# A change to a kernel

A Trainium2 kernel in Tile. Each change is traced through the code before it is run; then its result is given, and at the end why.

## The inputs

From the reference program:

~~~python
D_MODEL = 1024
BATCH = 1
SEQ = 1024
DEPTH = 1
GM_WIDTH = D_MODEL
GM_GROUPS = 8
GM_GROUP_DIM = GM_WIDTH // GM_GROUPS
GM_CHUNK = 128
SSM_D_INNER = 2 * D_MODEL
SSM_HEAD_DIM = 64
SSM_HEADS = SSM_D_INNER // SSM_HEAD_DIM
SSM_GROUPS = 8
SSM_HEADS_PER_GROUP = SSM_HEADS // SSM_GROUPS
SSM_STATE = 128
SSM_CONV = 4
SSM_CHUNK = 128
SSM_CONV_DIM = SSM_D_INNER + 2 * SSM_GROUPS * SSM_STATE
N_BRANCH = 2
SPLITS = (
    GM_WIDTH,
    2 * GM_WIDTH,
    3 * GM_WIDTH,
    3 * GM_WIDTH + SSM_D_INNER,
    3 * GM_WIDTH + SSM_D_INNER + SSM_CONV_DIM,
    3 * GM_WIDTH + SSM_D_INNER + SSM_CONV_DIM + SSM_HEADS,
    3 * GM_WIDTH + SSM_D_INNER + SSM_CONV_DIM + SSM_HEADS + D_MODEL,
)
N_IN = 3 * GM_WIDTH + SSM_D_INNER + SSM_CONV_DIM + SSM_HEADS + N_BRANCH * D_MODEL
EPS = 1e-6
kernel_name = "hybrid_gmlp_ssd_gated_merge"
_drawn_inputs = setup_inputs
def setup_inputs(seed: int = 0) -> dict:
    key = jax.random.key(seed)
    ks = jax.random.split(key, 24)
    nrm = jax.random.normal
    L, D = DEPTH, D_MODEL
    dt0 = jnp.exp(jax.random.uniform(ks[10], (L, SSM_HEADS), minval=np.log(1e-3), maxval=np.log(1e-1)))
    return {
        "x": nrm(ks[0], (BATCH, SEQ, D), jnp.float32),
        "c": nrm(ks[1], (BATCH, D), jnp.float32),
        "ada_w": nrm(ks[2], (L, D, 3 * D), jnp.float32) * D ** -0.5,
        "ada_b": 0.01 * nrm(ks[3], (L, 3 * D), jnp.float32),
        "norm_w": 1.0 + 0.1 * nrm(ks[4], (L, D), jnp.float32),
        "w_in": nrm(ks[5], (L, D, N_IN), jnp.float32) * D ** -0.5,
        "gm_ln_w": 1.0 + 0.1 * nrm(ks[6], (L, GM_WIDTH), jnp.float32),
        "gm_ln_b": 0.01 * nrm(ks[7], (L, GM_WIDTH), jnp.float32),
        "gm_ws": nrm(ks[8], (L, GM_GROUPS, GM_CHUNK, GM_CHUNK), jnp.float32) * GM_CHUNK ** -0.5,
        "gm_bs": 1.0 + 0.1 * nrm(ks[9], (L, GM_GROUPS, GM_CHUNK), jnp.float32),
        "conv_w": nrm(ks[11], (L, SSM_CONV, SSM_CONV_DIM), jnp.float32) * SSM_CONV ** -0.5,
        "conv_b": 0.01 * nrm(ks[12], (L, SSM_CONV_DIM), jnp.float32),
        "dt_bias": dt0 + jnp.log(-jnp.expm1(-dt0)),
        "a_log": jnp.log(jax.random.uniform(ks[13], (L, SSM_HEADS), minval=1.0, maxval=16.0)),
        "d_skip": 1.0 + 0.1 * nrm(ks[14], (L, SSM_HEADS), jnp.float32),
        "ssm_norm_w": 1.0 + 0.1 * nrm(ks[15], (L, SSM_D_INNER), jnp.float32),
        "w_proj_a": nrm(ks[16], (L, GM_WIDTH, D), jnp.float32) * GM_WIDTH ** -0.5,
        "w_proj_b": nrm(ks[17], (L, SSM_D_INNER, D), jnp.float32) * SSM_D_INNER ** -0.5,
        "w_out": nrm(ks[18], (L, D, D), jnp.float32) * D ** -0.5,
        "final_norm_w": 1.0 + 0.1 * nrm(ks[19], (D,), jnp.float32),
    }
def setup_inputs(seed=0):
    import zlib
    import numpy as np
    out = dict(_drawn_inputs(seed))
    spreads = {}
    factors = {'ada_b': 5.493,
     'gm_ln_w': 3.422,
     'gm_ln_b': 39.527,
     'conv_b': 24.003,
     'd_skip': 20.294,
     'gm_bs': 2.72}
    for name, (base, spread) in spreads.items():
        noise = np.random.default_rng([zlib.crc32(name.encode()), seed]).standard_normal(out[name].shape)
        drawn = base * np.exp(spread * noise) if base else spread * noise
        out[name] = __import__('jax').numpy.asarray(drawn.astype(out[name].dtype))
    for name, factor in factors.items():
        out[name] = (out[name] * factor).astype(out[name].dtype)
    return out
~~~

## The kernel

This version passes the check below. Parts that the changes do not touch are left out, as marked.

~~~python
from contextlib import ExitStack
import concourse.bass as bass
import concourse.tile as tile
from concourse import mybir
from concourse._compat import with_exitstack
from concourse.masks import make_identity
F32 = mybir.dt.float32
F32R = mybir.dt.float32r
I32 = mybir.dt.int32
AF = mybir.ActivationFunctionType
ALU = mybir.AluOpType
PSUM = bass.MemoryType.PSUM
DRAM = bass.MemoryType.DRAM
P = 128
D = 1024
S = 1024
KT = D // P
NCH = S // P
NG = 8
# ... lines 20 to 35 left out
):
    nc = tc.nc
    V, A, G, PE = nc.vector, nc.scalar, nc.gpsimd, nc.tensor
# ... lines 39 to 45 left out
    acs_d = dt_([NG, 4, HPG, 256], "acs_d")
    rs_d = [dt_([1, S], f"rs_d{g}") for g in range(NG)]
    v_d = dt_([NG, P, NCH * P], "v_d")
    ya_d = [dt_([P, S], f"ya_d{g}") for g in range(NG)]
    mt_d = [dt_([P, S], f"mt_d{g}") for g in range(NG)]
    yb_d = [dt_([P, S], f"yb_d{n}") for n in range(2 * NG)]
# ... lines 52 to 55 left out
    s_d = [dt_([P, 4, 6, 256], f"s_d{g}") for g in range(NG)]
# ... lines 57 to 59 left out
    pin = tc.keep_in_program_order
    def mm(acc, l, r, first=True, last=True):
        pin(PE.matmul(acc, l, r, start=first, stop=last))
# ... lines 63 to 72 left out
    ones = cst([P, P], "ones")
    G.memset(ones, 1.0)
    tri = cst([P, P], "tri")
    G.affine_select(out=tri, in_=ones, compare_op=ALU.is_ge, fill=0.0, base=0,
# ... lines 77 to 79 left out
    def rsqrt(dst, v, tmp):
        V.tensor_scalar(dst.bitcast(I32), v.bitcast(I32), -0.5, float(0x5F3759DF),
                        op0=ALU.mult, op1=ALU.add)
        for _ in range(3):
            V.tensor_mul(tmp, dst, dst)
            V.scalar_tensor_tensor(tmp, tmp, -0.5, v, op0=ALU.mult, op1=ALU.mult)
            V.scalar_tensor_tensor(dst, tmp, 1.5, dst, op0=ALU.add, op1=ALU.mult)
# ... lines 87 to 91 left out
    dskt = cst([P, 16], "dskt")
# ... lines 93 to 98 left out
    ssq = cst([P, NG * NCH], "ssq")
# ... lines 100 to 104 left out
    hpool = tc.tile_pool(name="hpool", bufs=1, reuse_waits="tile")
    hp = hpool.__enter__()
    BN = ("b11", "t1", "t2", "b22", "t3", "b21", "t4")
    bop = {}
    for nm in BN:
        bop[nm] = [[hp.tile([P, 512], F32R, name=f"{nm}{v}{k}", tag=f"{nm}{v}{k}") for k in range(4)] for v in "hl"]
# ... lines 111 to 127 left out
    with tc.tile_pool(name="p0", bufs=1, reuse_waits="tile") as p0:
# ... lines 129 to 150 left out
        at = 0
# ... lines 152 to 181 left out
        at = 0
# ... lines 183 to 186 left out
        def warm(n):
            for _ in range(n):
                mm(accs[2][1][:, 0:P], ident, ones)
# ... lines 190 to 194 left out
        pin(V.scalar_tensor_tensor(sc, sc, 1.0, par[:, 0:8], op0=ALU.add, op1=ALU.mult))
        pin(V.tensor_scalar_mul(sc, sc, 0.5))
        pin(V.tensor_copy(scz[:, :, 0:1], sc.unsqueeze(2)))
        def matvec(n):
            pms[n] = pm = ax(f"pm{n}")
            for i in range(KT):
                q = i % 4
                mm(pm[32 * q : 32 * q + 32, 0:256], scz[:, i, :], aw[n][:, i].rearrange("p j c -> p (j c)"),
# ... lines 203 to 206 left out
        def modulation(n):
            k, pm, row = KS[n], pms[n], mds[n]
            for j in range(2):
                mm(pm[:, 256 + j : 257 + j], row[:, j * P : (j + 1) * P], ones[:, 0:1])
            md = p0.tile([P, 2], F32, name=f"md{n}", tag="md", bufs=3)
            pin(V.tensor_add(md[:, 0:1], pm[:, 256:257], par[:, 16 + k : 17 + k]))
            pin(V.scalar_tensor_tensor(md[:, 1:2], pm[:, 257:258], par[:, 24 + k : 25 + k], par[:, 8 + k : 9 + k],
                                       op0=ALU.add, op1=ALU.mult))
            mds[n] = md
        def transposes(n, h):
            k = KS[n]
            px = pxs[n, h] if n + h == 0 else ax(f"px{n}_{h}", "px")
# ... lines 219 to 221 left out
        def rows_of_h(n, h):
# ... lines 223 to 235 left out
            else:
                pin(V.tensor_scalar(hf, px, md[:, 1:2], md[:, 0:1], op0=ALU.mult, op1=ALU.add))
# ... lines 238 to 259 left out
        def last_sums(step):
            b11, b12, b21, b22 = hfs[3, 0], hfs[3, 1], hfs.get((7, 0)), hfs.get((7, 1))
            if step == 0:
                V.tensor_sub(b11, b12, b11)
            elif step == 1:
# ... lines 265 to 269 left out
        def first_products(n):
            raw, wh, wl = wk[n]
            for h in halves(n):
                hh, hl = hhs[n, h]
                for lw, r in ((wh, hh), (wl, hh), (wh, hl)):
                    for i, c0 in enumerate((0, 32, 160)):
                        mm(accs[i][h], lw[:, c0 : c0 + P], r, n == 0 and lw is wh and r is hh,
                           n == KT - 1 and r is hl)
# ... lines 278 to 283 left out
        def square(t):
            pin(A.activation(junk, xt[t], AF.Square, accum_out=sq0[:, t : t + 1]))
        def factors(b):
            bs = slice(4 * b, 4 * b + 4)
            pin(V.tensor_scalar(sq0[:, bs], sq0[:, bs], 1.0 / D, EPS, op0=ALU.mult, op1=ALU.add))
            pin(G.tensor_tensor(rs[:, bs], sq0[:, bs], nhalf[:, bs], op=ALU.pow))
        def normed(t, half, eng):
            part = xt[t][:, half * 512 : (half + 1) * 512]
            if eng is A:
# ... lines 293 to 330 left out
        def small_parameters():
# ... lines 332 to 336 left out
            for hh in range(2):
                part = slice(hh * HD, (hh + 1) * HD)
                pin(V.tensor_copy(dskt[part, :], dsk.rearrange("p (i h) -> p i h", h=2)[part, :, hh]))
# ... lines 340 to 346 left out
        for n in range(KT):
            todo = prepare(n + 1) if n + 1 < KT else {}
            for at, _ in enumerate(first_products(n), 1):
# ... lines 350 to 372 left out
    def first_gate(i):
# ... lines 374 to 376 left out
        later(1 + i, store, th_d[(i - 1) * P : i * P, :], sg)
    def first_dt():
# ... lines 379 to 381 left out
        later(2, store, dt_d, dtt)
    def bank(name):
        if pairs_done:
            pairs_done.append(name)
            if len(pairs_done) % 4 == 2:
                return psum.tile([P, 512], F32, name=name, tag="px", bufs=2)
        return psum.tile([P, 512], F32, name=name, tag="bk", bufs=6)
    tasks = []
    slot = [0]
    def later(delay, f, *a):
        tasks.append((slot[0] + delay, f, a))
# ... lines 393 to 398 left out
    def wt(name, tag, bufs, dt=F32R):
        return (wsp if tag == "ws" else wp).tile([P, 512], dt, name=name, tag=tag, bufs=bufs)
    def pair_weights(name, c1, c2, pinned=False, parts_later=False):
        a = {}
        for nm, col, k0 in (("11", c1, 0), ("21", c2, 0), ("22", c2, 4), ("12", c1, 4)):
# ... lines 404 to 406 left out
        s1, s2, s4 = (wt(f"s{i}{name}", "ws", 8, F32) for i in (1, 2, 4))
        s3 = a["21"]
        parts = {"p1": a["11"], "p5": s1, "p6": s2, "p3": s4, "p2": a["12"], "p7": s3, "p4": a["22"]}
        ops = {}
        def parts_of(*nms):
            for nm in nms:
                if nm not in ops:
                    ops[nm] = wt(f"{nm}{name}h", "wh", 8), wt(f"{nm}{name}l", "wl", 8)
                (hi, lo), t, keep = ops[nm], parts[nm], pin if pinned or parts_later else lambda i: i
                keep(A.copy(hi, t))
                keep(V.tensor_sub(lo, t, f32(hi)))
        if pinned:
            for nm in parts:
                ops[nm] = wt(f"{nm}{name}h", "wh", 8), wt(f"{nm}{name}l", "wl", 8)
            parts_of("p1")
# ... lines 422 to 424 left out
            pin(V.tensor_sub(s2, s1, a["11"]))
# ... lines 426 to 429 left out
            def stage(n):
                if n == 0:
                    pin(V.tensor_sub(s4, a["12"], s2))
# ... lines 433 to 437 left out
                elif n == 2:
# ... lines 439 to 441 left out
                    seconds.extend(pair_weights(*todo[1][:3], parts_later=True))
                elif n == 3:
                    seconds[1]("p1")
# ... lines 445 to 449 left out
        else:
            V.tensor_add(s1, s3, a["22"])
            V.tensor_sub(s2, s1, a["11"])
            V.tensor_sub(s4, a["12"], s2)
# ... lines 454 to 456 left out
            parts_of("p1", "p5", "p6", "p3", "p2", "p7", "p4")
        return ops
    def product(ps, l, bn, first=True):
        (lh, ll), (rh, rl) = l, bop[bn]
        for n, (lw, r) in enumerate(((lh, rh), (lh, rl), (ll, rh))):
# ... lines 462 to 466 left out
    def pair(name, ops, done1, done2, after=None, whole=False):
        keep = pin if name in first_c1 and not p2r else lambda i: i
        after = after or (lambda n: None)
        def out(f, *a):
            with tc.high_priority():
                keep(f(*a))
        def p2():
            pz = bank(f"z{name}")
            product(pz, ops["p2"], "b21")
            out(V.tensor_add, c1[:, 0:512], c1[:, 0:512], pz)
        px = psum.tile([P, 512], F32, name=f"x{name}", tag="px", bufs=2)
        product(px, ops["p1"], "b11")
        c1 = first_c1.pop(name) if name in first_c1 else wide(f"c1{name}")
        out(A.copy, c1[:, 0:512], px)
        after(0)
        py = bank(f"y{name}")
# ... lines 483 to 487 left out
        if pending:
            pending.pop()()
# ... lines 490 to 517 left out
    bst = gx.tile([P, NCH, NG, 6], F32, name="bst", tag="bst")
    mv = gx.tile([P, NCH, 2], F32, name="mv", tag="mv")
    vr = gx.tile([P, 3, NCH], F32, name="vr", tag="vr")
    def dt_part1():
# ... lines 522 to 525 left out
        later(2, dt_part1a, dtt, sm1, sm2)
    def dt_part1a(dtt, sm1, sm2):
# ... lines 528 to 532 left out
        pt = bank("pdtt")
        for ch in range(NCH):
            tp(pt[:, ch * NH : (ch + 1) * NH], dtt[:, ch * P : (ch + 1) * P], ident[0:NH, 0:NH])
        V.tensor_tensor(v3(dtr), v3(pt[:, 0:n]), bc(dtb), op=ALU.add)
        V.scalar_tensor_tensor(e, dtr, -1.0, dtr, op0=ALU.mult, op1=ALU.max)
        A.activation(e, e, AF.Exp, scale=-1.0)
        later(2, dt_part1b, e, q, pl, dtr, dth, adt)
    def dt_part1b(e, q, pl, dtr, dth, adt):
# ... lines 541 to 545 left out
        later(2, dt_part1c, e, q, pl, dtr, dth, adt, (17, 15, 13, 11))
    def dt_part1c(e, q, pl, dtr, dth, adt, ms):
        for m in ms:
            V.scalar_tensor_tensor(pl, pl, 1.0 / m, q, op0=ALU.add, op1=ALU.mult)
        if ms[-1] == 11:
            later(2, dt_part1c, e, q, pl, dtr, dth, adt, (9, 7, 5, 3))
        else:
            later(2, dt_part1d, e, pl, dtr, dth, adt)
    def dt_part1d(e, pl, dtr, dth, adt):
        v3 = lambda t: t.rearrange("p (a b) -> p a b", a=NCH)
        bc = lambda t: t.unsqueeze(1).to_broadcast([P, NCH, NH])
        V.scalar_tensor_tensor(pl, pl, 1.0, e, op0=ALU.add, op1=ALU.mult)
        V.tensor_scalar(dtr, dtr, 0.0, 0.5, op0=ALU.max, op1=ALU.mult)
# ... lines 559 to 563 left out
        later(8, dt_part2, dth, adt)
    def dt_part2(dth, adt):
        n = NCH * NH
        pa = bank("pacs")
        mm(pa[:, 0:n], tri, adt)
        mm(pa[:, n : 2 * n], ones, adt)
# ... lines 570 to 574 left out
        later(3, dt_part3)
    def dt_part3():
        act = wide("act")[0:NH, :]
        for q in range(2):
            pt = bank(f"pact{q}")
# ... lines 580 to 583 left out
        for g in range(NG):
            store(acs_d[g].rearrange("s h t -> h s t"),
                  act[HPG * g : HPG * (g + 1), :].rearrange("h (s t) -> h s t", s=4))
    def mix_weights():
        load(bsb, gm_bs.rearrange("g t -> (g t)").unsqueeze(0).to_broadcast([P, D]))
        wsn = wide("wsn").rearrange("p (g s) -> p g s", g=NG)
        load(wsn, gm_ws.rearrange("g t s -> t g s"))
        G.affine_select(out=wsn, in_=wsn, compare_op=ALU.is_ge, fill=0.0, base=0,
                        pattern=[[0, NG], [-1, P]], channel_multiplier=1)
        later(4, mix_weights2, wsn)
    def mix_weights2(wsn):
        nonlocal wst
        wst = gx.tile([P, NG, P], F32, name="wst", tag="wst")
        for q in range(2):
            pw = bank(f"pw{q}")
# ... lines 599 to 601 left out
        later(3, mix_weights3)
    def mix_weights3():
        for q in range(2):
            pr = bank(f"prs{q}")
            mm(pr, ones, wst[:, q * 4 : q * 4 + 4, :].rearrange("p a b -> p (a b)"))
            for i in range(4):
                g = q * 4 + i
                gs = slice(g * P, (g + 1) * P)
                V.scalar_tensor_tensor(bsb[:, gs], pr[:, i * P : (i + 1) * P], lnb[:, g : g + 1], bsb[:, gs],
                                       op0=ALU.mult, op1=ALU.add)
    gacc = [None]
    def gate_part(ks):
        if gacc[0] is None:
            gacc[0] = wide("gacc")
        for k in ks:
# ... lines 617 to 620 left out
            else:
                V.scalar_tensor_tensor(gacc[0], w, sc[:, k : k + 1], gacc[0], op0=ALU.mult, op1=ALU.add)
        if ks[-1] == KT - 1:
            gb = gm.tile([P, D], F32, name="gb", tag="bsb")
            load(gb, ada_b[:, 2048:3072].to_broadcast([P, D]))
            later(3, gate_part2, gb)
    def gate_part2(gb):
        for n in range(2):
            pg = bank(f"pg{n}")
            ns = slice(n * 512, (n + 1) * 512)
            mm(pg, ones, gacc[0][:, ns])
            V.tensor_add(gb[:, ns], pg, gb[:, ns])
        V.tensor_scalar_mul(gb, gb, 0.5)
        for k in range(KT):
            later(7 + 11 * k, gated_weights, gb, k)
    def gated_weights(gb, k):
        w = wide(f"wog{k}")
        load(w, w_out[k * P : (k + 1) * P, :])
        G.tensor_mul(w, w, gb)
# ... lines 640 to 648 left out
    def wb_parts(i, name, at, n, t):
        hl = pre.tile([P, n, 2, P], F32R, name=f"{name}{i}", tag=name)
        A.copy(hl[:, :, 0], t)
        later(1, wb_low, i, hl, at, n, t)
# ... lines 653 to 656 left out
    def wb_quarter(i):
# ... lines 658 to 660 left out
        later(1, wb_sums, i)
    def wb_sums(i):
        raw = wbr.pop(i)
# ... lines 664 to 670 left out
    def v_done(g):
        def done(cv):
            A.activation(cv, cv, AF.Gelu_apprx_tanh)
            vn = wide(f"vn{g}")
            later(3 if g < 6 else 2, v_natural, g, cv, vn, 0)
            later(4 if g < 6 else 3, v_natural, g, cv, vn, 1)
        return done
    def v_natural(g, cv, vn, q):
        pt = bank(f"pv{g}_{q}")
# ... lines 680 to 687 left out
    def v_stats():
# ... lines 689 to 692 left out
        V.scalar_tensor_tensor(vr[:, 2, :], mv[:, :, 0], -1.0, vr[:, 1, :], op0=ALU.mult, op1=ALU.mult)
# ... lines 694 to 700 left out
    def mix(g):
        vn = vns.pop(g)
        ya = wide(f"ya{g}")
        gs = slice(g * P, (g + 1) * P)
        for q in range(2):
            pm = bank(f"mix{g}_{q}")
            for i in range(4):
                ch = 4 * q + i
                mm(pm[:, i * P : (i + 1) * P], vn[:, ch * P : (ch + 1) * P], wst[:, g, :])
            V.scalar_tensor_tensor(
                ya[:, q * 512 : (q + 1) * 512].rearrange("p (a b) -> p a b", a=4),
                pm.rearrange("p (a b) -> p a b", a=4), lnw[:, g : g + 1],
                bsb[:, gs].unsqueeze(1).to_broadcast([P, 4, P]), op0=ALU.mult, op1=ALU.add)
# ... lines 714 to 725 left out
    def conv_done(i, g, r):
        def done(cc):
            ac = wide(f"ac{i}")
            A.activation(ac, cc, AF.Identity, scale=conv_wt[:, 3, i : i + 1], bias=conv_bt[:, i : i + 1])
            for s in (1, 2, 3):
                V.scalar_tensor_tensor(ac[:, s:], cc[:, : S - s], conv_wt[:, 3 - s, i : i + 1], ac[:, s:],
                                       op0=ALU.mult, op1=ALU.add)
# ... lines 733 to 748 left out
    for g in range(0, NG, 2):
        jobs.append((f"v{g}", COL_V + g * P, COL_V + (g + 1) * P, v_done(g), v_done(g + 1), None))
    convs = []
    for g in range(NG):
# ... lines 753 to 757 left out
    for g in range(NG):
# ... lines 759 to 762 left out
    for g in range(NG):
        jobs.append(convs.pop(0))
        jobs.append((f"uz{g}", COL_ZG + g * P, COL_U + g * P, zg_done(g), u_done(g), g))
    light = [p for q in zip(light, gpairs[:5] + [None] * 3) for p in q if p]
    while convs:
        jobs.append(convs.pop(0))
        for _ in range(1 if len(convs) in (1, 4, 7) else 2):
            jobs.append(light.pop(0))
# ... lines 771 to 774 left out
    nstep, nst = [0], [0]
    class Group:
        def __init__(self, g):
            self.g, self.pre, self.st, self.yz, self.y = g, {}, None, {}, {}
        def fetch(self, s):
            g, nm = self.g, f"{self.g}_{s}"
            n = nstep[0] % NSET
            nstep[0] += 1
            pool, b = (p2r, 2) if n < 2 else (p2q, NSET - 2)
            dcy = pool.tile([P, HPG, 2, P], F32, name=f"dcy{nm}", tag="dcy", bufs=b)
            load(dcy.rearrange("p h i l -> p (h i l)"),
                 acs_d[g, s].rearrange("h t -> (h t)").unsqueeze(0).to_broadcast([P, HPG * 256]))
            sl = pool.tile([P, 6, 256], F32, name=f"sl{nm}", tag="sl", bufs=b)
            load(sl, s_d[g][:, s])
            if n < 2:
                ea = p2r.tile([P, 2, 256], F32, name=f"ea{nm}", tag="ea", bufs=2)
            else:
                ea = turn(ea_r, f"ea{nm}", F32).rearrange("p (j t) -> p j t", j=2)
            self.pre[s] = (sl, dcy, ea)
        def decay(self, s):
            g = self.g
            sl, dcy, ea = self.pre[s]
# ... lines 797 to 800 left out
            G.affine_select(out=d8, in_=d8, compare_op=ALU.is_ge, fill=-1e30, base=0,
                            pattern=[[0, 2 * HPG], [1, P]], channel_multiplier=-1)
            sub = fac(nacs, g, s)
            for i in range(2):
                for h in range(HPG):
                    A.activation(dcy[:, h, i, :], dcy[:, h, i, :], AF.Exp, bias=sub[:, i, h : h + 1])
        def prep(self, s):
            g, nm = self.g, f"{self.g}_{s}"
            sl, dcy, ea = self.pre[s]
            px, pc = bank(f"px{nm}"), bank(f"pc{nm}")
            for i in range(2):
                tsl = slice(i * P, (i + 1) * P)
                mm(pc[:, i * P : (i + 1) * P], sl[:, 1, tsl], sl[:, 0, tsl])
                tp(pc[:, 256 + i * P : 256 + (i + 1) * P], sl[:, 1, tsl], ident)
                tp(px[:, i * 256 : i * 256 + P], sl[:, 2, tsl], ident)
                tp(px[:, i * 256 + P : i * 256 + 256], sl[:, 3, tsl], ident)
            x4 = px.rearrange("p (i h w) -> p i h w", i=2, h=HPG)
            xs = []
            for v, f in (("xd", dthq), ("xe", dde)):
                t = p2x.tile([P, 512], F32, name=f"{v}{nm}", tag=v, bufs=3)
                V.tensor_tensor(t.rearrange("p (i h w) -> p i h w", i=2, h=HPG), x4,
                                fac(f, g, s).unsqueeze(3).to_broadcast([P, 2, HPG, HD]), op=ALU.mult)
                xs.append(t)
            d3 = dcy.rearrange("p h i l -> p h (i l)")
            V.tensor_tensor(d3, d3, pc[:, 0:256].unsqueeze(1).to_broadcast([P, HPG, 256]), op=ALU.mult)
            bn = p2x.tile([P, 256], F32, name=f"bn{nm}", tag="bn", bufs=3)
            A.copy(bn, pc[:, 256:512])
            self.pre[s] = (sl, dcy, bn, xs[0], xs[1], ea)
        def front(self, s):
            g, nm = self.g, f"{self.g}_{s}"
            sl, dcy, bn, xd, xe, ea = self.pre[s]
            v3 = lambda t: t.rearrange("p (h w) -> p h w", h=HPG)
            yi = bank(f"yi{nm}")
            for i in range(2):
                for h in range(HPG):
                    j, hh = h // 2, h % 2
                    mm(yi[hh * HD : (hh + 1) * HD, j * 256 + i * P : j * 256 + (i + 1) * P],
                       xd[:, i * 256 + h * HD : i * 256 + (h + 1) * HD], dcy[:, h, i, :])
            sp = bank(f"sp{nm}")
            self.y[s] = yi
            self.sts = [self.st]
            for i in range(2 if s < NCH // 2 - 1 else 1):
                mm(sp[:, i * 256 : (i + 1) * 256], bn[:, i * P : (i + 1) * P], xe[:, i * 256 : (i + 1) * 256])
            for i in range(2 if s < NCH // 2 - 1 else 1):
                pool, tag, b = st_r[nst[0] % 4 if nst[0] % 4 < 3 else 2]
                nst[0] += 1
                s2 = pool.tile([P, 512 if pool is hp else 256], F32, name=f"st{nm}_{i}", tag=tag, bufs=b)[:, 0:256]
                if self.st is None:
                    V.tensor_copy(s2, sp[:, 0:256])
                else:
                    G.tensor_mul(v3(s2), v3(self.st),
                                 fac(cd, g, s)[:, i].unsqueeze(2).to_broadcast([P, HPG, HD]))
                    V.tensor_add(s2, s2, sp[:, i * 256 : (i + 1) * 256])
                self.st = s2
                self.sts.append(s2)
        def back(self, s):
            sl = self.pre[s][0]
            yn = bank(f"yn{self.g}_{s}")
            for i in range(2):
                if self.sts[i] is not None:
                    for j in range(2):
                        mm(yn[:, j * 256 + i * P : j * 256 + (i + 1) * P], self.sts[i][:, j * P : (j + 1) * P],
                           sl[:, 0, i * P : (i + 1) * P])
            self.evacuate(s, self.y.pop(s), yn)
            if s % 2:
                self.post(s // 2)
        def evacuate(self, s, yi, yn):
            g, nm = self.g, f"{self.g}_{s}"
            sl, ea = self.pre[s][0], self.pre[s][5]
            if s % 2 == 0:
                self.yz[s // 2] = p2r.tile([P, 2, 512], F32, name=f"yz{nm}", tag="w4", bufs=4)
            yz = self.yz[s // 2][:, :, (s % 2) * 256 : (s % 2 + 1) * 256]
            y1 = turn(y1_r, f"y1{nm}", F32).rearrange("p (j t) -> p j t", j=2)
            for j in range(2):
                V.scalar_tensor_tensor(y1[:, j], sl[:, 2 + j], dskt[:, 2 * g + j : 2 * g + j + 1],
                                       yi[:, j * 256 : (j + 1) * 256], op0=ALU.mult, op1=ALU.add)
            m = turn(ym_r, f"ym{nm}", F32).rearrange("p (j t) -> p j t", j=2)
            t0 = 0 if s else P
            V.tensor_tensor(m[:, :, t0:], yn.rearrange("p (j l) -> p j l", j=2)[:, :, t0:], ea[:, :, t0:], op=ALU.mult)
            G.tensor_add(y1[:, :, t0:], y1[:, :, t0:], m[:, :, t0:])
            G.tensor_mul(yz, y1, sl[:, 4:6])
        def post(self, q):
            g = self.g
            for j in range(2):
                store(yb_d[2 * g + j][:, q * 512 : (q + 1) * 512], self.yz[q][:, j])
            yz = self.yz[q]
            if g < NG - 2 or q == 0:
                later(5, self.squares, yz, [yz[:, j] for j in range(2)])
                later(17, self.post2, q, yz[:, 0])
            else:
                sq = [turn(r, f"sq{g}", F32) for r in (y1_r, ym_r)]
                later(1, self.squares, yz, sq, pin)
                later(9, self.post2, q, sq[0])
        def squares(self, yz, sq, keep=lambda i: i):
            for j in range(2):
                keep(A.activation(sq[j], yz[:, j], AF.Square))
            keep(G.tensor_add(sq[0], sq[0], sq[1]))
        def post2(self, q, sq):
            g = self.g
            pq = bank(f"pq{g}_{q}")
            for i in range(4):
                mm(pq[:, i : i + 1], sq[:, i * P : (i + 1) * P], ones[:, 0:1])
            V.tensor_scalar(ssq[:, g * NCH + q * 4 : g * NCH + q * 4 + 4], pq[:, 0:4], 1.0 / 256, EPS,
                            op0=ALU.mult, op1=ALU.add)
            if q == 1:
                c8 = slice(g * NCH, (g + 1) * NCH)
                G.tensor_tensor(ssq[:, c8], ssq[:, c8], nhalf, op=ALU.pow)
                if g < NG - 2:
                    later(8, self.post3)
        def post3(self):
            g = self.g
            pr = rows_bank[0](f"pr{g}")
            tp(pr[0:NCH, 0:P], ssq[:, g * NCH : (g + 1) * NCH], ident)
            row = (cwt, tri)[g % 2][0:NCH, :]
            V.tensor_copy(row, pr[0:NCH, 0:P])
            store(rs_d[g].rearrange("o (c p) -> (o c) p", p=P), row)
    groups = [Group(g) for g in range(NG)]
    rows_bank = [bank]
    order = [(2 * r + j, s) for r in range(NG // 2) for s in range(4) for j in range(2)]
    done_f, done_d = [0], [0]
    def fetch(n):
        while done_f[0] < min(n, len(order)):
            g, s = order[done_f[0]]
            groups[g].fetch(s)
            done_f[0] += 1
    def decays(n):
        while done_d[0] < min(n, len(order)):
            g, s = order[done_d[0]]
            groups[g].decay(s)
            done_d[0] += 1
    def start_ssd():
        fetch(2)
        for n in range(2):
            later(3 + 5 * n, decays, n + 1)
            g, s = order[n]
            later(13 + n, groups[g].prep, s)
    def stats():
        v_stats()
        mix_load(0)
    later(216, dt_part1)
    later(9, mix_weights)
    for i in range(4):
        later(145 + 14 * i, gate_part, [2 * i, 2 * i + 1])
    yas, was, war, ya_raw, ya_tags = [], {}, {}, {}, {}
    room = [f"{nm}{v}{k}" for nm in BN for v in "hl" for k in range(4)]
    def take(name, tag=None, dt=F32R):
        return hp.tile([P, 512], dt, name=name, tag=tag or room.pop(0))
    def ring(n):
        return [room.pop(0) for _ in range(n)], [0]
    def turn(r, name, dt=F32R):
        tags, at = r
        at[0] += 1
        return take(name, tags[(at[0] - 1) % len(tags)], dt)
    def ya_load(k):
        ya_tags[k] = tags = [room.pop(0) for _ in range(4)]
        yh, yl = ([take(f"y{v}{k}{i}", tags[2 * n + i]) for i in range(2)] for n, v in enumerate("hl"))
# ... lines 957 to 965 left out
    war_r, wah_r, wal_r = [], [], []
    def wa_load(dd):
        war[dd] = []
        for i in range(2):
            wr = turn(war_r[0], f"wa{dd}_{i}", F32)
# ... lines 971 to 973 left out
    def wa_block(dd):
        was[dd] = []
        for i, wr in enumerate(war.pop(dd)):
            wh, wl = turn(wah_r[0], f"wah{dd}_{i}"), turn(wal_r[0], f"wal{dd}_{i}")
# ... lines 978 to 980 left out
    def beside(n):
# ... lines 982 to 984 left out
        elif n == 1:
            for r, c in ((war_r, 2), (wah_r, 2), (wal_r, 2)):
                r.append(ring(c))
            wa_load(0)
            more = [room.pop(0) for _ in range(2)]
            room.extend(more)
# ... lines 991 to 1000 left out
    held, seconds = [], []
# ... lines 1002 to 1005 left out
    ps1 = tc.tile_pool(name="ps1", bufs=1, space=PSUM, reuse_waits="tile")
    psum = ps1.__enter__()
    p2r = None
    for n, (name, _, _, d1, d2, g) in enumerate(todo):
        if n == 4:
            later(5, stats)
        if n == NPRE:
# ... lines 1013 to 1016 left out
            for i in range(len(quarters)):
                later(2 + 43 * i // 10, wb_quarter, i)
# ... lines 1019 to 1030 left out
        if n + 2 == len(todo):
            wspool.__exit__(None, None, None)
            p2xpool = tc.tile_pool(name="p2x", bufs=1, side="right", reuse_waits="tile")
            p2x = p2xpool.__enter__()
            start_ssd()
        if g is not None:
            later(1 if g else 3, mix, g)
            if g + 1 < NG:
                later(7, mix_load, g + 1)
        if n + 1 == len(todo):
            pair(name, ops, lambda t: held.append((d1, t)), lambda t: held.append((d2, t)), beside, True)
        else:
            pair(name, ops, d1, d2, ops.get("after"), n in (3, len(jobs) - 1))
        ops = nxt if n else seconds[0]
    wpool.__exit__(None, None, None)
    p2qpool = tc.tile_pool(name="p2q", bufs=1, side="right", reuse_waits="tile")
    p2q = p2qpool.__enter__()
    def proj_a():
        for dd in range(KT):
            if dd + 2 < KT:
                wa_load(dd + 2)
            ths, pms = [], []
            for h in range(2):
                th = turn(tha_r, f"tha{dd}_{h}", F32)
                load(th, th_d[dd * P : (dd + 1) * P, h * 512 : (h + 1) * 512])
                ths.append(th)
                pms.append(bank(f"pma{dd}_{h}"))
            for k in range(KT):
                wh, wl = was[dd][k // 4]
                yh, yl = yas[k]
                ks = slice(k % 4 * P, (k % 4 + 1) * P)
                for n, (lw, r) in enumerate(((wh, yh), (wh, yl), (wl, yh))):
                    for h in range(2):
                        mm(pms[h], lw[:, ks], r[h], k + n == 0, k == KT - 1 and n == 2)
                    yield
                if k == 1 and dd + 1 < KT:
                    wa_block(dd + 1)
            keep = pin if dd == KT - 1 else lambda i: i
            for h in range(2):
                keep(V.scalar_tensor_tensor(ths[h], ths[h], 1.0, pms[h], op0=ALU.add, op1=ALU.mult))
            for h in range(2):
                keep(nc.scalar.dma_start(mt_d[dd][:, h * 512 : (h + 1) * 512], ths[h]))
    for r in (war_r, wah_r, wal_r):
        r[0][0].extend(room.pop(0) for _ in range(2))
    tha_r, ea_r, y1_r, ym_r = (ring(c) for c in (4, 3, 2, 2))
    st_r = [(hp, room.pop(0), 1), (p2x, "st", 1), (p2q, "st", 2)]
    fetch(4)
    wa_load(1)
    fetch(5)
    while tasks:
        run_tasks()
    pairs_done.append("")
    for k in (6, 7):
        ya_operand(k)
    decays(3)
    for f, t in held:
        f(t)
    decays(4)
    fill = proj_a()
    left = [3 * KT * KT]
    def draw(n):
        for _ in range(n):
            left[0] -= next(fill, 1) is None
    def item(f, s):
        with tc.high_priority():
            f(s)
        run_tasks()
    def step(n, *fs):
        for f in fs:
            item(getattr(groups[order[n][0]], f), order[n][1])
    draw(6)
    for n in range(2):
        step(n, "front")
        draw(10)
    for n in range(len(order)):
# ... lines 1106 to 1116 stand in the diff
    room.extend(ea_r[0] + [st_r[0][1]])
    room.extend(tag for k in range(KT - 2) for tag in ya_tags[k])
    draw(left[0] - 5)
    def banks(name, c):
        return [psb.tile([P, 512], F32, name=f"{name}{j}", tag=f"b{c}{j}") for j in range(4)]
    big_r = [0]
    def big(name, dt=F32):
        pool, tag, b = ((p2r, "dcy", 2), (p2q, "dcy", 3), (p2q, "dcy", 3), (p2q, "dcy", 3), (p2r, "w4", 4),
                        (p2r, "w4", 4), (p2r, "dcy", 2), (p2r, "w4", 4), (p2r, "w4", 4))[big_r[0] % 9]
        big_r[0] += 1
        return pool.tile([P, S], dt, name=name, tag=tag, bufs=b)
    tags_of = {}
    def slot_tile(name, dt=F32):
        tag = room.pop(0)
        t = hp.tile([P, 512], dt, name=name, tag=tag)
        tags_of[name] = tag
        return t
    def give(name):
        room.append(tags_of.pop(name))
    n_gate = [0]
    def gate_slot(name):
        n_gate[0] += 1
        pool, tag, b = ((p2x, "xd", 3), (p2x, "xe", 3), (p2r, "ea", 2), (p2x, "xd", 3), (p2x, "xe", 3), (p2x, "xd", 3),
                        (p2x, "xe", 3), (p2r, "ea", 2))[n_gate[0] % 8]
        return pool.tile([P, 512], F32, name=name, tag=tag, bufs=b)
    first, rest = room[:3], room[10:21]
    del room[10:21], room[:3]
    rb_r, bh_r, bl_r = (([first[n]] + [rest.pop(0) for _ in range(c)], [0]) for n, c in enumerate((3, 4, 4)))
    yt, rbs = {}, {}
    def y_load(n, h):
        hs = slice(h * 512, (h + 1) * 512)
        if n % 2 == 0:
            rbs[n // 2, h] = rb = turn(rb_r, f"rb{n}_{h}", F32)
            load(rb, rs_d[n // 2][:, hs].to_broadcast([P, 512]))
        yt[n, h] = t = slot_tile(f"yn{n}_{h}")
        load(t, yb_d[n][:, hs])
    def y_norm(n, h):
        t = yt[n, h]
        V.scalar_tensor_tensor(t, t, snw[:, n : n + 1], rbs[n // 2, h], op0=ALU.mult, op1=ALU.mult)
    units = [(nm, k) for nm in ("p1", "p2", "p5", "p3", "p6", "p7", "p4") for k in range(KT)]
    aops, bops, raws = {}, {}, {}
    fresh = {"p1": (0, 0), "p2": (KT, 0), "p5": (0, 1), "p3": (KT, 1)}
    def loads(u):
        nm, k = units[u]
        if nm in fresh:
# ... lines 1162 to 1164 left out
        if nm in WB:
            load(f32(t), wb_d[k][:, WB[nm]])
        else:
            raws[u] = raw = gate_slot(f"{nm}r{k}")
            n = k if nm == "p1" else KT + k
            load(raw, w_proj_b[n * P : (n + 1) * P, 0:512])
    def operands(u):
        nm, k = units[u]
        if nm in fresh:
# ... lines 1174 to 1177 left out
        t = {"p1": b11, "p2": b21, "p5": b12, "p3": b22, "p6": b12, "p7": b11, "p4": b21}[nm]
        if nm == "p5":
            V.tensor_sub(b12, b12, b11)
        elif nm == "p6":
            V.tensor_sub(b12, b22, b12)
            give(f"yn{KT + k}_1")
        elif nm == "p7":
            V.tensor_sub(b11, b12, b11)
        hi, lo = turn(bh_r, f"{nm}bh{k}"), turn(bl_r, f"{nm}bl{k}")
        keep = pin if u < 4 else lambda i: i
        keep(A.copy(hi, t))
        keep(V.tensor_sub(lo, t, f32(hi)))
        bops[u] = hi, lo
        if nm not in WB:
            a, raw = aops[u], raws.pop(u)
            keep(A.copy(a[:, 0], raw))
            keep(V.tensor_sub(a[:, 1], raw, f32(a[:, 0])))
        if nm == "p6":
            V.tensor_sub(b21, b21, b12)
        elif nm == "p7":
            give(f"yn{k}_0")
            give(f"yn{k}_1")
        elif nm == "p4":
            give(f"yn{KT + k}_0")
    def multiply(u, ps):
        nm, k = units[u]
        first = nm in ("p1", "p2", "p5")
        a, (bh, bl) = aops.pop(u), bops.pop(u)
        for j in range(4):
            js = slice(j * P, (j + 1) * P)
            for n, (v, r) in enumerate(((0, bh), (0, bl), (1, bh))):
# ... lines 1209 to 1211 left out
    def gate_load(b, h):
        hs = slice(h * 512, (h + 1) * 512)
        th, ma = gate_slot(f"tg{b}_{h}"), gate_slot(f"ma{b}_{h}")
        load(th, th_d[(KT + b) * P : (KT + b + 1) * P, hs])
        load(ma, mt_d[b][:, hs])
        gates[b, h] = th, ma
    mhl = {}
    places = []
    def m_slot(name):
        if m_sl:
            if not places:
                pool, b = m_sl.pop(0)
                t = pool.tile([P, 3, 512], F32R, name=f"m{name}", tag="sl", bufs=b)
                places.extend(t[:, i] for i in range(3))
            return places.pop(0)
        return places.pop(0) if places else slot_tile(name, F32R)
    m_sl = [(p2r, 2), (p2q, 3), (p2q, 3), (p2q, 3), (p2r, 2)]
    GATES = {"p5": (0, 0), "p6": (0, 1), "p7": (4, 1), "p4": (4, 0)}
    def merged(b, h, c, name):
        th, ma = gates.pop((b, h))
        V.scalar_tensor_tensor(th, th, 1.0, c, op0=ALU.add, op1=ALU.mult)
        V.tensor_add(th, th, ma)
        hi, lo = m_slot(f"mh{b}_{h}"), m_slot(f"ml{b}_{h}")
        if name:
            give(name)
        A.copy(hi, th)
        V.tensor_sub(lo, th, f32(hi))
        mhl[b, h] = hi, lo
    LEAD, LOAD = 4, 6
    def ahead(u):
        if u + LOAD < len(units):
            loads(u + LOAD)
        if u + LEAD < len(units):
            operands(u + LEAD)
    for u in range(LOAD):
        loads(u)
        if u > 1:
            operands(u - 2)
    draw(left[0] + 1)
    room.extend(tag for k in (KT - 2, KT - 1) for tag in ya_tags[k])
    for tags, _ in (war_r[0], wah_r[0], wal_r[0], tha_r, y1_r, ym_r):
        room.extend(tags)
    ps1.__exit__(None, None, None)
    ps3 = tc.tile_pool(name="ps3", bufs=1, space=PSUM, reuse_waits="tile")
    psb = ps3.__enter__()
    wo, wor = {}, {}
    KO = (4, 5, 6, 7, 0, 1, 2, 3)
    def wo_load(k):
        wor[k] = [[slot_tile(f"wo{v}{k}_{c}", F32R) for v in "hl"] for c in range(2)]
        for c in range(2):
            load(f32(wor[k][c][1]), wo_d[k][:, c * 512 : (c + 1) * 512])
    def wo_parts(k):
        for hi, lo in wor[k]:
            A.copy(hi, f32(lo))
            V.tensor_sub(lo, f32(lo), f32(hi))
        wo[k] = wor.pop(k)
    psx = psy = None
    sums, more = [], []
    for u, (nm, k) in enumerate(units):
        if k == 0:
            if nm == "p1":
                psy = banks("yp2", "y")
                psx = banks("x", "x")
                rows_bank[0] = lambda name: psy[int(name[2:]) - 6]
            elif nm == "p5":
                psy = banks(f"y{nm}", "y")
            elif nm == "p6":
                room.extend(rb_r[0])
            ps = psy if nm in ("p2", "p5", "p3") else psx
        multiply(u, ps)
        ahead(u)
        if nm == "p1" and k in (4, 5):
            groups[NG - 6 + k].post3()
        if k % 2 and nm in GATES:
            gate_load(GATES[nm][0] + k // 2, GATES[nm][1])
        if nm in ("p7", "p4") and k % 2 == 0:
            n = k // 2 + (4 if nm == "p4" else 0)
            kept = 2 * (16 - len(mhl)) - len(places) - 3 * len(m_sl)
            if len(room) >= 4 + kept and len(wor) + len(wo) < KT:
                wo_load(KO[len(wor) + len(wo)])
        if nm == "p4" and k % 2 and wor:
            wo_parts(next(iter(wor)))
        if k % 2 and more and nm not in ("p2", "p5"):
            merged(*more.pop(0))
        if k == KT - 1:
            for j in range(4):
                with tc.high_priority():
                    if nm == "p1":
                        t = slot_tile(f"c11_{j}")
                        A.copy(t, psx[j])
                        more.append((j, 0, t, f"c11_{j}"))
                    elif nm == "p2":
                        V.tensor_add(more[j][2], more[j][2], psy[j])
                    elif nm in ("p5", "p3"):
                        t = slot_tile(f"{nm}_{j}")
                        A.copy(t, psy[j])
                        sums.append(t)
                    elif nm == "p6":
                        V.tensor_add(sums[4 + j], sums[4 + j], psx[j])
                        more.append((j, 1, sums[4 + j], f"p3_{j}"))
                    elif nm == "p7":
                        V.tensor_add(sums[j], sums[j], psx[j])
                        more.append((4 + j, 1, sums[j], f"p5_{j}"))
                    elif nm == "p4":
                        merged(4 + j, 0, psx[j], None)
    room.extend(bh_r[0] + bl_r[0])
    for n in KO:
        if n not in wo:
            if n not in wor:
                wo_load(n)
            wo_parts(n)
    ps3.__exit__(None, None, None)
    ps4 = ctx.enter_context(tc.tile_pool(name="ps4", bufs=1, space=PSUM, reuse_waits="tile"))
# ... lines 1325 to 1328 left out
    def inv_root(sq):
        y, t, v = sq[:, 2:3], sq[:, 3:4], sq[:, 1:2]
        V.tensor_scalar(t, sq[:, 0:1], 1.0 / D, EPS, op0=ALU.mult, op1=ALU.add)
        V.tensor_scalar(y.bitcast(I32), t.bitcast(I32), -0.5, float(0x5F3759DF), op0=ALU.mult, op1=ALU.add)
        V.tensor_scalar_mul(v, t, -0.5)
        for _ in range(3):
            V.scalar_tensor_tensor(t, y, y, v, op0=ALU.mult, op1=ALU.mult)
            V.scalar_tensor_tensor(y, t, 1.5, y, op0=ALU.add, op1=ALU.mult)
        return y
    def out_product(ps, t, k, c, cs):
        tsl = slice(t % 4 * P, (t % 4 + 1) * P)
        for a, b in ((0, 0), (0, 1), (1, 0)):
            mm(ps, mhl[k, t // 4][a][:, tsl], wo[k][c][b][:, cs], k == KO[0] and a + b == 0, k == KO[-1] and a == 1)
    xrs = {}
    def ask_x(t):
        xrs[t] = p2q.tile([P, S], F32, name=f"xr{t}", tag="dcy", bufs=3)
        load(xrs[t], x[t * P : (t + 1) * P, :])
    tiles = [4, 5, 6, 7, 0, 1, 2, 3]
# ... lines 1347 to 1355 left out
    for n, t in enumerate(tiles):
        tsl = slice(t * P, (t + 1) * P)
        xr = xrs.pop(t)
# ... lines 1359 to 1361 left out
        sq = dthq[:, 4 * n : 4 * n + 4]
        last = n == NCH - 1
        if last:
            py = [one(f"po{t}_{h}") for h in range(3)]
# ... lines 1366 to 1370 left out
        for m, (ps, c0, w) in enumerate(pieces):
# ... lines 1372 to 1374 left out
            if last:
                V.tensor_add(r[:, cs], ps, xr[:, cs])
                A.activation(xr[:, cs], r[:, cs], AF.Square, accum_out=part[:, m : m + 1])
                G.tensor_mul(r[:, cs], r[:, cs], fnw[:, cs])
        if last:
            V.scalar_tensor_tensor(sq[:, 0:1], part[:, 0:1], part[:, 1:2], part[:, 2:3], op0=ALU.add, op1=ALU.add)
            y = inv_root(sq)
# ... lines 1382 to 1385 left out
        else:
            V.tensor_add(r, pw, xr)
            A.activation(xr, r, AF.Square, accum_out=sq[:, 0:1])
            y = inv_root(sq)
            V.scalar_tensor_tensor(r, r, y, fnw, op0=ALU.mult, op1=ALU.mult)
# ... lines 1391 to 1398 left out
def kernel(**inputs):
# ... lines 1400 to 1410 left out
    for i, (shape, dtype) in enumerate(_OUTS):
# ... lines 1412 to 1418 left out
~~~

## The check

Each version is built for the chip and then run in the instruction-level simulator with its race detector on. The run must end, and the outputs must be finite and agree with the reference within bounds. A version can fail by a data race, a semaphore race, a deadlock, NaN or inf, wrong values, a read of memory that it has not written, or a refusal by the build. The simulator fills memory that was never written with NaN and refuses most reads of bytes that still belong to an earlier tile. Tile gives a tile its slot at its first write; tiles of one tag take their slots in the order in which the code first writes them, while other ready work may be reordered; a deadlock over slots is found when the kernel is built.

## Change 1, to the kernel above

~~~diff
--- before.py
+++ after.py
@@ -1106,11 +1106,14 @@
         if n > 1:
             step(n, "front")
             draw(10 if n == 2 else 4 + n % 2)
-        step(n, "back")
+        if n:
+            step(n - 1, "back")
         if n + 2 < len(order):
             step(n + 2, "prep")
-        fetch(n + 6)
+        if n:
+            fetch(n + 5)
         decays(n + 4)
+    step(len(order) - 1, "back")
     while tasks:
         draw(2)
         run_tasks()
~~~

### Trace

1. The diff, in order.
   - Hunk 1a: `back` of step n becomes `back` of step n-1, skipped at n=0. It touches the `yn`, `yi` and `sp` banks, the state tiles `st`, and `sl`, `ea`, `yz`.
   - Hunk 1b: `fetch(n + 6)` becomes `fetch(n + 5)`, skipped at n=0. It touches tags `dcy`, `sl`, `ea`.
   - Hunk 1c: `step(len(order) - 1, "back")` is added after the loop.

2. Coverage. The loop runs `back` for 0..30 and the added line runs 31, each once. `fetch(5)` precedes the loop, so n=0 `decays(4)` finds `pre`. At n=1, `fetch(6)` precedes `decays(5)`; at n=26, `fetch(31)` precedes `decays(30)`; at n=27, `fetch(32)` completes the order. No key is missing.

3. Does `front(n)` overwrite `self.sts` before `back(n-1)` reads it? `order` alternates groups g and g+1, so `front(n)` belongs to the other group. `front(n+1)` of the same group follows `back(n-1)`. The Python values are right.

4. Loaded tiles: the fetch of item n+4 now follows `back(n-1)`; before, the fetch of item n+5 followed `back(n)`. The distance is five items both times, so the `sl` ring keeps its spacing. `xd`, `xe`, `bn` (3 bufs) end in `front`, which is not moved relative to `prep`. This closes.

5. State slots. `st_r` by `nst % 4`: 0 is hp (1), 1 is p2x "st" (1), 2 and 3 are p2q "st" (2). In the first round `front(0)` makes states 0,1; `front(1)` 2,3; `front(2)` 4,5; `front(3)` 6,7; `front(4)` 8,9. State 9 needs the only p2x slot, held by state 5. State 5 is `self.st` on entering `front(4)`, so it is `sts[0]` and is read by the matmuls of `back(4)`. `V.tensor_add(s2, s2, sp[:, 256:512])` into state 9 therefore cannot run before those reads, and bank `sp4` stays occupied until `back(4)` has read state 5. Before the change, `back(4)` followed `front(4)` with only a draw between. Now `front(5)` stands between, and every `mm` is pinned.

6. Which banks does that need? `bank` uses tag "px" (2 bufs) when `len(pairs_done) % 4 == 2`, else "bk" (6). `append("")` makes the length 1. The bodies of the `held` callbacks are left out; counting none there:
   - `draw(6)`: pma0_0 at 2, pma0_1 at 3.
   - `front(0)`: 4,5. `front(1)`: 6,7. The draws reach 26, past the 24 yields of one dd, so pma1 takes 8,9.
   - n=0: px2, pc2 at 10,11. n=1: yn0 12, px3, pc3 at 13,14.
   - n=2: yi2 15, sp2 16, draws 36, yn1 17, px4, pc4 at 18,19.
   - n=3: yi3 20, sp3 21, draws 41, yn2 22, px5, pc5 at 23,24.

7. Does n=3 already stop? At yn2 the "bk" holders are pma1 (8,9), yi2, sp2, yi3, sp3: six of six. yn2 is number 22, a "px" bank, and earlier "px" tenants are transient or released. It passes with nothing spare.

8. n=4: yi4 25, sp4 26 ("px"), draws 45, yn3 27, px6, pc6 at 28,29. "bk" holds 8,9,20,21,25,27, again six. It passes.

9. n=5: yi5 is 30 ("px"), sp5 31. `draw(5)` takes the total to 50, past 48, so pma2 takes 32,33. Then `back(4)` asks for yn4, number 34, "px" again. The two "px" slots hold sp4 (26) and yi5 (30). sp4 waits for state 9, which waits for `back(4)` to read state 5. yi5 is read only in `evacuate(5)`, after the matmuls of `back(5)`, later on the pinned PE order. The matmuls of `back(4)` cannot get yn4. The cycle closes.

10. Does this hang on the hidden offset? With yi(n) at p, sp(n-1) stands at p-4, so both are "px" whenever p is 2 mod 4. Five banks per trip make p pass through all residues, apart from insertions. A long-lived `pma` accumulator in "px" then makes three holders for two slots. Up to seven banks (two pma, two yi, two sp, one yn) must coexist across 6+2 slots; inserted pma and pq banks disturb the alignment repeatedly. Another offset would move the stop, hardly remove it. From step 2 on, the old order kept yi, sp and yn of one step together and had no such overlap.

11. Weighing: data, indices and loads close. The bank and state slots form a cycle that waits cannot break, and allocation would find it while building, before any value is computed. The forecast is a deadlock; the remaining doubt is the unseen callbacks' bank count.

Verdict before the run: it deadlocks (chance of passing: 10 in 100).

### Result

The version deadlocked.

~~~text
DeadlockException: Deadlock detected!
Tile wah5_1_10102 (needed by I-10104, InstTensorCopy from kernel.py::978) is waiting for a slot of tag 'b21h3' of pool 'hpool' (bufs=1); all of that tag's slots are held by wah3_1_9257.
Tile st3_2_1_9756 (needed by I-9757, InstTensorTensor from kernel.py::851) is waiting for a slot of tag 'st' of pool 'p2x' (bufs=1); all of that tag's slots are held by st3_1_1_9572.
Tile pq1_1_9799 (needed by I-9800, InstMatmult from kernel.py::62) is waiting for a slot of tag 'px' of pool 'ps1' (bufs=2); all of that tag's slots are held by pma3_0_9585, sp3_2_9750.
Tile sl4_1_9881 (needed by I-9882, InstDMACopy from kernel.py::68) is waiting for a slot of tag 'sl' of pool 'p2q' (bufs=3); all of that tag's slots are held by sl2_3_9541, sl3_2_9469, sl5_0_9811.
Tile ea4_1_9883 (needed by I-9961, InstActivation from kernel.py::798) is waiting for a slot of tag 't4h3' of pool 'hpool' (bufs=1); all of that tag's slots are held by ea3_2_9471.
If the tiles on a line above must be live at the same time, raise bufs= for their tag or give some of them another tag.
  line 1417, in kernel: with _tile.TileContext(nc, schedule_with_timeline_sim=True) as tc:
~~~

## Trying a fix

Step 5 has the mechanism; step 9 places it too early. Item 13 is group 3, step 2: `st3_2_1` is state 25 and needs the p2x slot of state 21, `st3_1_1`, which `back(13)` reads. Until then `sp3_2` keeps its bank. `pq1_1` wants "px", held by `sp3_2` and `pma3_0`; its matmul likely runs after `front(14)` and before `back(13)`, so the pinned PE order closes the cycle. Hunk 1a set it off by moving `back` behind the next `front`. The repair must keep short-lived banks clear of long-lived ones. Two each of pma, yi and sp fill the six "bk" slots; everything else can pass through the two "px" slots. Choosing by name in `bank` cures all offsets, whereas more state slots would need unproven SBUF space.

~~~diff
--- before.py
+++ after.py
@@ -382,8 +382,6 @@
         later(2, store, dt_d, dtt)
     def bank(name):
-        if pairs_done:
-            pairs_done.append(name)
-            if len(pairs_done) % 4 == 2:
-                return psum.tile([P, 512], F32, name=name, tag="px", bufs=2)
+        if pairs_done and name[:2] not in ("pm", "yi", "sp"):
+            return psum.tile([P, 512], F32, name=name, tag="px", bufs=2)
         return psum.tile([P, 512], F32, name=name, tag="bk", bufs=6)
     tasks = []
~~~

Before `back(n-1)`, "bk" holds at most two pma, two yi and two sp: six of six. Older tenants need only earlier PE work to leave. The yn, px, pc, pq and pr banks use "px" and leave after evacuation, so each pinned matmul waits only on earlier ones. No memory is added. The risk is a left-out callback that keeps a bank, or another ring that the first deadlock hid; neither shows in the printed counts. Chance of passing: 82 in 100.

The patched version passed the check.

The run confirms that separating long-lived from short-lived banks cures the fault for the check; the patched version was not run on a chip. "after `front(14)`" was a guess at `run_tasks`: `pq1_1_9799` precedes `sl5_0_9811`, asked for by `fetch(18)` in trip 13, so it precedes `front(14)`. "all offsets" is unproven. Short-lived banks now share two slots. The state slot still holds `sp` until `back`; `st_r` is another place to mend, not tried here.

## Why change 1 failed

A PSUM bank asked for on a pinned queue must not wait for a bank whose release needs a later matmul on that queue; the rule follows from the pin in `mm` and from slot ownership. In the passing kernel only the draw and the one `run_tasks()` call that `item` makes after `front` stood between `front` 13 and `back` 13. After the change `back` 12, `prep` 15 and `front` 14, each with its own `run_tasks()` call, stand there too, and `pq1_1` is asked for in that gap.

On a chip. The build stops while the instructions are being ordered, so no program exists and nothing reaches a chip.

The trace in hindsight. Step 5 decided it: a state add waits for a `back` now further away, and holds its `sp` bank. Step 9 is false in place: "The matmuls of `back(4)` cannot get yn4. The cycle closes." The build got past that point. The false premise is "yi5 is read only in `evacuate(5)`, after the matmuls of `back(5)`": that read is an unpinned `V.scalar_tensor_tensor` that needs only `sl`, `dskt`, `yi` and a `y1` slot, so it may be scheduled before those matmuls and free the bank. Step 7's "six of six" and step 8's "again six" count `yi` banks as held on the same premise. Step 5's "with only a draw between" is also not exact: `item` calls `run_tasks()` after `front`, so a delayed task can run there as well.

Step 6 took no banks from the left-out `held` callbacks, but its offset fits the message: carried on, with `post2` falling after the `prep` items (an assumption, since the body of `run_tasks` is left out), the count puts `pma3_0` at 66, `sp3_2` at 78 and `pq1_1` at 82, all "px". Step 10 rightly expected `pma` and `pq` banks to matter, though its "seven banks" sum and its overlap of yi(n) with sp(n-1) rest on the premise that `yi` stays held.

To carry over. When a consumer step is moved behind the next producer step on a pinned queue, follow each state tile whose slot a later state reuses to its last reader, and list every call, delayed tasks included, that can ask for a PSUM slot in the widened gap.
